# A change to a kernel

A Trainium2 kernel in Tile. Each change is traced through the code before it is run; then its result is given, and at the end why.

## The inputs

From the reference program:

~~~python
D_MODEL = 1024
BATCH = 1
SEQ = 256
DEPTH = 2
HGRN_HEADS = 8
HGRN_EXPAND = 128
HGRN_VDIM = 128
HGRN_KEY_WIDTH = HGRN_HEADS * HGRN_EXPAND
HGRN_VAL_WIDTH = HGRN_HEADS * HGRN_VDIM
HGRN_SCALE = HGRN_EXPAND ** -0.5
CHUNK = 64
F_MIN = 1e-6
CONV_CH = D_MODEL
CONV_K = 3
D_FF = 2816
N_EXPERTS = 8
TOP_K = 2
EPS = 1e-6
N_DENSE = (DEPTH + 1) // 2
N_MOE = DEPTH // 2
IN_SPLITS = (HGRN_KEY_WIDTH, HGRN_KEY_WIDTH, HGRN_VAL_WIDTH, HGRN_VAL_WIDTH,
             CONV_CH, CONV_CH, CONV_CH, D_MODEL, D_MODEL)
IN_WIDTH = sum(IN_SPLITS)
kernel_name = "hgrn2_shortconv_gated_merge_moe"
_drawn_inputs = setup_inputs
def setup_inputs(seed: int = 0) -> dict:
    key = jax.random.key(seed)
    ks = jax.random.split(key, 20)
    nrm = lambda k, shape, fan_in: jax.random.normal(k, shape, jnp.float32) * (fan_in ** -0.5)
    gain = lambda k, shape: 1.0 + 0.05 * jax.random.normal(k, shape, jnp.float32)
    return {
        "x": jax.random.normal(ks[0], (BATCH, SEQ, D_MODEL), jnp.float32),
        "w_in": nrm(ks[1], (DEPTH, D_MODEL, IN_WIDTH), D_MODEL),
        "lower_bounds": 0.1 * jax.random.normal(ks[2], (DEPTH, HGRN_KEY_WIDTH), jnp.float32),
        "hgrn_norm_w": gain(ks[3], (DEPTH, HGRN_VDIM)),
        "conv_w": nrm(ks[4], (DEPTH, CONV_K, CONV_CH), CONV_K),
        "w_proj_hgrn": nrm(ks[5], (DEPTH, HGRN_VAL_WIDTH, D_MODEL), HGRN_VAL_WIDTH),
        "w_proj_conv": nrm(ks[6], (DEPTH, CONV_CH, D_MODEL), CONV_CH),
        "w_out": nrm(ks[7], (DEPTH, D_MODEL, D_MODEL), D_MODEL),
        "norm_mix": gain(ks[8], (DEPTH, D_MODEL)),
        "norm_ffn": gain(ks[9], (DEPTH, D_MODEL)),
        "dense_w1": nrm(ks[10], (N_DENSE, D_MODEL, D_FF), D_MODEL),
        "dense_w3": nrm(ks[11], (N_DENSE, D_MODEL, D_FF), D_MODEL),
        "dense_w2": nrm(ks[12], (N_DENSE, D_FF, D_MODEL), D_FF),
        "router_w": nrm(ks[13], (N_MOE, D_MODEL, N_EXPERTS), D_MODEL),
        "expert_w1": nrm(ks[14], (N_MOE, N_EXPERTS, D_MODEL, D_FF), D_MODEL),
        "expert_w3": nrm(ks[15], (N_MOE, N_EXPERTS, D_MODEL, D_FF), D_MODEL),
        "expert_w2": nrm(ks[16], (N_MOE, N_EXPERTS, D_FF, D_MODEL), D_FF),
        "final_norm": gain(ks[17], (D_MODEL,)),
    }
def setup_inputs(seed=0):
    import zlib
    import numpy as np
    out = dict(_drawn_inputs(seed))
    spreads = {}
    factors = {'lower_bounds': 4.987}
    for name, (base, spread) in spreads.items():
        noise = np.random.default_rng([zlib.crc32(name.encode()), seed]).standard_normal(out[name].shape)
        drawn = base * np.exp(spread * noise) if base else spread * noise
        out[name] = __import__('jax').numpy.asarray(drawn.astype(out[name].dtype))
    for name, factor in factors.items():
        out[name] = (out[name] * factor).astype(out[name].dtype)
    return out
~~~

## The kernel

This version passes the check below.

~~~python
from contextlib import ExitStack, nullcontext
import concourse.bass as bass
import concourse.tile as tile
from concourse import mybir
from concourse._compat import with_exitstack
from concourse.masks import make_identity
F32 = mybir.dt.float32
F32R = mybir.dt.float32r
I32 = mybir.dt.int32
AF = mybir.ActivationFunctionType
ALU = mybir.AluOpType
AX = mybir.AxisListType
D = 1024
KT = D // 128
S = 256
TT = S // 128
H = 8
NL = 2
FF = 2816
NE = 8
EPS = 1e-6
F_MIN = 1e-6
QSCALE = 128 ** -0.5
FCH = [(c, min(512, FF - c)) for c in range(0, FF, 512)]
@with_exitstack
def trunk_kernel(ctx: ExitStack, tc: tile.TileContext, x, w_in, lower_bounds, hgrn_norm_w, conv_w,
                 w_proj_hgrn, w_proj_conv, w_out, norm_mix, norm_ffn, dense_w1, dense_w3,
                 dense_w2, router_w, expert_w1, expert_w3, expert_w2, final_norm, out):
    nc = tc.nc
    PS = bass.MemoryType.PSUM
    consts = ctx.enter_context(tc.tile_pool(name="consts", bufs=1))
    raws = ctx.enter_context(tc.tile_pool(name="raws", bufs=4))
    his = ctx.enter_context(tc.tile_pool(name="his", bufs=3))
    los = ctx.enter_context(tc.tile_pool(name="los", bufs=2))
    big = ctx.enter_context(tc.tile_pool(name="big", bufs=1))
    small = ctx.enter_context(tc.tile_pool(name="small", bufs=2))
    psum = ctx.enter_context(tc.tile_pool(name="psum", bufs=2, space=PS))
    def bc_row(ap1d, n):
        return bass.AP(tensor=ap1d.tensor, offset=ap1d.offset, ap=[[0, 128], [1, n]])
    def split(src, hi, lo):
        nc.scalar.activation(hi, src, AF.Copy)
        nc.vector.tensor_tensor(lo, src, hi.bitcast(F32), op=ALU.subtract)
    ring = {"raw": [None], "lo": [None], "once": [], "n": {"raw": 0, "lo": 0}, "fine": 0, "order": []}
    def from_ring(kind, pool, shape, dt):
        if kind == "raw" and ring["once"]:
            tag = ring["once"].pop(0)
        else:
            slots_ = ring[kind]
            tag = slots_[ring["n"][kind] % len(slots_)]
            ring["n"][kind] += 1
        if tag is None:
            return pool.tile(shape, dt, tag=kind, name="w" + kind)
        return big.tile(shape, dt, tag=tag, name="w" + kind)
    def wload(src2d, k0, nk, c0, ncol):
        ap = src2d[k0 * 128:(k0 + nk) * 128, c0:c0 + ncol].rearrange("(k p) c -> p k c", p=128)
        r = from_ring("raw", raws, [128, nk, ncol], F32)
        nc.sync.dma_start(r, ap)
        hi = his.tile([128, nk, ncol], F32R, tag="hi", name="whi")
        lo = from_ring("lo", los, [128, nk, ncol], F32R)
        order = ring["order"].pop(0) if ring["order"] else (None, None)
        step = 512 if ring["fine"] else nk * ncol
        ring["fine"] = max(ring["fine"] - 1, 0)
        rf, hf, lf = (a.rearrange("p k c -> p (k c)") for a in (r, hi, lo))
        for k in range(0, nk * ncol, step):
            ks = slice(k, k + step)
            with behind(order[0]):
                nc.scalar.activation(hf[:, ks], rf[:, ks], AF.Copy)
            with behind(order[1]):
                nc.vector.tensor_tensor(lf[:, ks], rf[:, ks], hf[:, ks].bitcast(F32), op=ALU.subtract)
        return hi, lo
    def behind(ins):
        return nullcontext() if ins is None else tc.issue_after(ins.ins)
    def ORDER(a, d):
        return [(None, None), (None, None), (None, d), (a, d)]
    beside = []
    def tick():
        while beside:
            try:
                next(beside[0])
                return
            except StopIteration:
                beside.pop(0)
    def flush(left=0):
        while len(beside) > left:
            tick()
    def mm_cols(src2d, c0, ncol, hh, hl):
        nct = ncol // 128
        ps = psum.tile([128, nct, S], F32, tag="mm", name="psb")
        nh = (KT * ncol + 2047) // 2048
        per = KT // nh
        for half in range(nh):
            wh, wl = wload(src2d, half * per, per, c0, ncol)
            for k in range(per):
                kt = half * per + k
                for ct in range(nct):
                    cs = slice(ct * 128, ct * 128 + 128)
                    first = kt == 0 and ct % 2 == 0
                    last = kt == KT - 1
                    o = ps[:, ct, :]
                    nc.tensor.matmul(o, wh[:, k, cs], hh[:, kt, :], start=first, stop=False,
                                     skip_group_check=True)
                    nc.tensor.matmul(o, wh[:, k, cs], hl[:, kt, :], start=False, stop=False,
                                     skip_group_check=True)
                    nc.tensor.matmul(o, wl[:, k, cs], hh[:, kt, :], start=False, stop=last,
                                     skip_group_check=True)
            tick()
        return ps
    def mm_toks(src2d, c0, hh, hl):
        ps = psum.tile([128, TT, 512], F32, tag="mm", name="psa")
        for half in range(2):
            wh, wl = wload(src2d, half * 4, 4, c0, 512)
            for k in range(4):
                kt = half * 4 + k
                for t in range(TT):
                    ts = slice(t * 128, t * 128 + 128)
                    o = ps[:, t, :]
                    nc.tensor.matmul(o, hh[:, kt, ts], wh[:, k, :], start=kt == 0, stop=False)
                    nc.tensor.matmul(o, hh[:, kt, ts], wl[:, k, :], start=False, stop=False)
                    nc.tensor.matmul(o, hl[:, kt, ts], wh[:, k, :], start=False, stop=kt == KT - 1)
            tick()
        return ps
    xt = consts.tile([128, TT, D], F32, name="xt")
    xsrc = x[0].rearrange("(t p) d -> p t d", p=128)
    prow = consts.tile([104, 128], F32, name="prow")
    nc.sync.dma_start(xt[:, 0, :], xsrc[:, 0, :])
    nc.sync.dma_start(xt[:, 1, :], xsrc[:, 1, :])
    LB, CONV, MIX, FFN_, FIN = 0, 16, 64, 80, 96
    nc.sync.dma_start(prow[LB:CONV, :], lower_bounds.rearrange("l (h k) -> (l h) k", k=128))
    nc.sync.dma_start(prow[CONV:MIX, :], conv_w.rearrange("l j (c p) -> (l j c) p", p=128))
    nc.sync.dma_start(prow[MIX:FFN_, :], norm_mix.rearrange("l (c p) -> (l c) p", p=128))
    nc.sync.dma_start(prow[FFN_:FIN, :], norm_ffn.rearrange("l (c p) -> (l c) p", p=128))
    nc.sync.dma_start(prow[FIN:104, :], final_norm.rearrange("(c p) -> c p", p=128))
    ident = consts.tile([128, 128], F32, name="ident")
    make_identity(nc, ident)
    mhalf = consts.tile([128, 2 * H], F32, name="mhalf")
    nc.vector.memset(mhalf, -0.5)
    msq = consts.tile([128, 2, TT], F32, name="msq")
    rstd = consts.tile([128, TT], F32, name="rstd")
    def square(t, dh, junk):
        cs = slice(dh * 512, dh * 512 + 512)
        nc.scalar.activation(junk[:, t, cs], xt[:, t, cs], AF.Square, scale=1.0 / 32,
                             accum_out=msq[:, dh, t:t + 1])
    def make_rstd():
        nc.vector.scalar_tensor_tensor(rstd, msq[:, 0, :], EPS, msq[:, 1, :], op0=ALU.add, op1=ALU.add)
        nc.gpsimd.tensor_tensor(rstd, rstd, mhalf[:, 0:TT], op=ALU.pow)
    def big8(tag, shape, dt=F32):
        return big.tile(shape, dt, tag=tag, name=tag)
    def normed(h):
        ring["fine"] = 4
        make_rstd()
        d = nc.vector.tensor_scalar(h[:, 0, :], xt[:, 0, :], rstd[:, 0:1], None, op0=ALU.mult)
        a = nc.scalar.activation(h[:, 1, :], xt[:, 1, :], AF.Copy, scale=rstd[:, 1:2])
        ring["order"] = ORDER(a, d)
    h0 = big8("tokA", [128, TT, D])
    for t in range(TT):
        for dh in range(2):
            square(t, dh, h0)
    normed(h0)
    pcp = psum.tile([128, 512], F32, tag="o", name="pcp")
    nc.tensor.transpose(pcp[:, 0:104], prow, ident[0:104, 0:104])
    pcol = consts.tile([128, 104], F32, name="pcol")
    nc.vector.tensor_copy(pcol, pcp[:, 0:104])
    def to_cols(src, tags, w=None):
        hh, hl = (big8(tag, [128, KT, S], F32R) for tag in tags)
        for j in range(KT // 2):
            ps = psum.tile([128, 2, S], F32, tag="so"[j % 2], name="pst")
            for i in range(2):
                kt = 2 * j + i
                for t in range(TT):
                    nc.tensor.transpose(ps[:, i, t * 128:t * 128 + 128],
                                        src[:, t, kt * 128:kt * 128 + 128], ident)
            if w is None:
                split(ps, hh[:, 2 * j:2 * j + 2, :], hl[:, 2 * j:2 * j + 2, :])
            else:
                for i in range(2):
                    kt = 2 * j + i
                    scaled_split(ps[:, i, :], pcol[:, w + kt:w + kt + 1], hh[:, kt, :], hl[:, kt, :])
        return hh, hl
    def scaled_split(src, wcol, hi, lo):
        nc.scalar.activation(hi, src, AF.Copy, scale=wcol)
        return nc.vector.scalar_tensor_tensor(lo, src, wcol, hi.bitcast(F32), op0=ALU.mult, op1=ALU.subtract)
    mix0 = to_cols(h0, ("hlA", "hlB"), MIX)
    lb = consts.tile([128, NL, H], F32, name="lb")
    om = consts.tile([128, NL, H], F32, name="om")
    l0, l1 = pcol[:, 0:8], pcol[:, 8:16]
    sm = consts.tile([128, 6, H], F32, name="sm")
    mx, e0, e1, sinv, s0, s1 = (sm[:, i, :] for i in range(6))
    nc.vector.tensor_tensor(mx, l0, l1, op=ALU.max)
    nc.vector.tensor_tensor(e0, l0, mx, op=ALU.subtract)
    nc.vector.tensor_tensor(e1, l1, mx, op=ALU.subtract)
    nc.scalar.activation(sm[:, 1:3, :], sm[:, 1:3, :], AF.Exp)
    nc.vector.tensor_tensor(sinv, e0, e1, op=ALU.add)
    nc.vector.reciprocal(sinv, sinv)
    nc.vector.tensor_tensor(s0, e0, sinv, op=ALU.mult)
    nc.vector.tensor_tensor(s1, e1, sinv, op=ALU.mult)
    nc.vector.tensor_tensor(lb[:, 0, :], s0, s0, op=ALU.subtract)
    nc.vector.tensor_tensor(lb[:, 1, :], s0, s1, op=ALU.add)
    nc.vector.tensor_tensor(lb[:, 1, :], lb[:, 1, :], s0, op=ALU.subtract)
    nc.vector.tensor_scalar(om, lb, -1.0, 1.0, op0=ALU.mult, op1=ALU.add)
    lt = consts.tile([128, NE, NE], F32, name="lt")
    nc.gpsimd.memset(lt, 1.0)
    nc.gpsimd.affine_select(out=lt, in_=lt, pattern=[[1, NE], [-1, NE]], compare_op=ALU.is_ge,
                            fill=0.0, base=-1, channel_multiplier=0)
    up = consts.tile([128, 128], F32, name="up")
    nc.gpsimd.memset(up, 1.0)
    nc.gpsimd.affine_select(out=up, in_=up, pattern=[[1, 128]], compare_op=ALU.is_ge, fill=0.0,
                            base=-1, channel_multiplier=-1)
    ones = consts.tile([128, 128], F32, name="ones")
    nc.gpsimd.memset(ones, 1.0)
    iota = consts.tile([128, 128], F32, name="iota")
    nc.gpsimd.iota(iota, pattern=[[1, 128]], base=0, channel_multiplier=0,
                   allow_small_or_imprecise_dtypes=True)
    bmask = consts.tile([128, 32, 4], F32, name="bmask")
    nc.gpsimd.memset(bmask, 1.0)
    nc.gpsimd.affine_select(out=bmask, in_=bmask, pattern=[[-4, 32], [0, 4]], compare_op=ALU.is_ge,
                            fill=0.0, base=0, channel_multiplier=1)
    nc.gpsimd.affine_select(out=bmask, in_=bmask, pattern=[[4, 32], [1, 4]], compare_op=ALU.is_ge,
                            fill=0.0, base=0, channel_multiplier=-1)
    levels = [4, 8, 16, 32, 64]
    masks = {}
    for m in levels[:3]:
        mk = consts.tile([128, 64 // m, m], F32, name=f"mask{m}")
        nc.gpsimd.memset(mk, 1.0)
        nc.gpsimd.affine_select(out=mk, in_=mk, pattern=[[-2 * m, 64 // m], [0, m]],
                                compare_op=ALU.is_ge, fill=0.0, base=0, channel_multiplier=1)
        nc.gpsimd.affine_select(out=mk, in_=mk, pattern=[[2 * m, 64 // m], [0, m]],
                                compare_op=ALU.is_ge, fill=0.0, base=m - 1, channel_multiplier=-1)
        masks[m] = mk
    def scores(fc, kk, qq, st):
        mul = lambda o, a, b: nc.vector.tensor_tensor(o, a, b, op=ALU.mult)
        rc = big8("bu", [128, 2, 1024])
        for g in range(2):
            fl, kf, qf = (a[g].rearrange("p h t -> p (h t)") for a in (fc, kk, qq))
            f4, k4, q4, r4 = (a.rearrange("p (b r) -> p b r", r=4) for a in (fl, kf, qf, rc[:, g]))
            mul(f4[:, :, 0], f4[:, :, 0], f4[:, :, 1])
            mul(f4[:, :, 3], f4[:, :, 3], f4[:, :, 2])
            yield
            nc.vector.reciprocal(r4[:, 0:128, 1:4], f4[:, 0:128, 1:4])
            yield
            nc.vector.reciprocal(r4[:, 128:256, 1:4], f4[:, 128:256, 1:4])
            yield
            mul(k4[:, :, 0], k4[:, :, 0], f4[:, :, 1])
            mul(k4[:, :, 2:4], k4[:, :, 2:4], r4[:, :, 2:4])
            mul(q4[:, :, 0], q4[:, :, 0], r4[:, :, 1])
            mul(q4[:, :, 2:4], q4[:, :, 2:4], f4[:, :, 2:4])
            yield
            for t in range(TT):
                ts = slice(t * 128, t * 128 + 128)
                ps = psum.tile([128, 4, 128], F32, tag="s", name="psd")
                for i in range(4):
                    nc.tensor.matmul(ps[:, i, :], kk[g][:, i, ts], qq[g][:, i, ts], start=i == 0, stop=True,
                                     skip_group_check=True)
                for i in range(4):
                    nc.vector.copy_predicated(st[g][t][:, i, :].rearrange("p (b r) -> p b r", r=4),
                                              bmask.bitcast(I32),
                                              ps[:, i, :].rearrange("p (b r) -> p b r", r=4))
            mul(k4, k4, f4[:, :, 3:4].to_broadcast([128, 256, 4]))
            mul(q4, q4, f4[:, :, 0:1].to_broadcast([128, 256, 4]))
            mul(f4[:, :, 0:1], f4[:, :, 0:1], f4[:, :, 3:4])
            yield
            for m in levels:
                nb = 64 // m
                for t in range(TT):
                    ps = psum.tile([128, 4, nb, m], F32, tag="s", name="psl")
                    qv = qq[g][:, :, t * 128:t * 128 + 128].rearrange("p h (b r) -> p h b r", r=2 * m)
                    sv = st[g][t].rearrange("p h (b r) -> p h b r", r=2 * m)
                    if m >= 32:
                        for b in range(nb):
                            rows = slice(2 * m * b, 2 * m * b + m)
                            for i in range(4):
                                nc.tensor.matmul(ps[rows, i, b, :], kk[g][:, i, t * 128 + 2 * m * b:t * 128 + 2 * m * b + m],
                                                 qv[:, i, b, m:2 * m], start=i == 0, stop=True,
                                                 skip_group_check=True)
                            nc.scalar.activation(sv[rows, :, b, m:2 * m], ps[rows, :, b, :], AF.Copy)
                        continue
                    for i in range(4):
                        nc.tensor.matmul(ps[:, i], kk[g][:, i, t * 128:t * 128 + 128],
                                         qv[:, i, :, m:2 * m], start=i == 0, stop=True,
                                         skip_group_check=True)
                    for i in range(4):
                        nc.vector.copy_predicated(sv[:, i, :, m:2 * m], masks[m].bitcast(I32), ps[:, i])
                n2 = 1024 // (2 * m)
                tv, kv, qv = (a.rearrange("p (b r) -> p b r", r=2 * m) for a in (fl, kf, qf))
                ta, tb = tv[:, :, 0:1], tv[:, :, m:m + 1]
                mul(kv[:, :, 0:m], kv[:, :, 0:m], tb.to_broadcast([128, n2, m]))
                mul(qv[:, :, m:2 * m], qv[:, :, m:2 * m], ta.to_broadcast([128, n2, m]))
                if m < 64:
                    mul(ta, ta, tb)
                yield
            ps = psum.tile([128, 4, 128], F32, tag="s", name="psx")
            for i in range(4):
                nc.tensor.matmul(ps[:, i, :], kk[g][:, i, 0:128], qq[g][:, i, 128:256], start=i == 0, stop=True,
                                 skip_group_check=True)
            nc.scalar.activation(st[g][2], ps, AF.Copy)
            yield
    def readout(st, v, gw, on):
        oss = small.tile([128, TT * H], F32, tag="oss", name="oss")
        orr = small.tile([128, TT * H], F32, tag="orr", name="orr")
        for t in range(TT):
            for g in range(2):
                ps = psum.tile([128, 4, 128], F32, tag="o", name="pso")
                for i in range(4):
                    hs = slice((g * 4 + i) * 128, (g * 4 + i) * 128 + 128)
                    if t == 0:
                        nc.tensor.matmul(ps[:, i, :], st[g][0][:, i, :], v[:, 0, hs], start=i == 0,
                                         stop=True, skip_group_check=True)
                    else:
                        nc.tensor.matmul(ps[:, i, :], st[g][2][:, i, :], v[:, 0, hs], start=i == 0,
                                         stop=False, skip_group_check=True)
                        nc.tensor.matmul(ps[:, i, :], st[g][1][:, i, :], v[:, 1, hs], start=False,
                                         stop=True, skip_group_check=True)
                c0 = t * H + g * 4
                for i in range(4):
                    hs = slice((g * 4 + i) * 128, (g * 4 + i) * 128 + 128)
                    nc.scalar.activation(on[:, t, hs], ps[:, i, :], AF.Square,
                                         accum_out=oss[:, c0 + i:c0 + i + 1])
                r = orr[:, c0:c0 + 4]
                nc.vector.tensor_scalar(r, oss[:, c0:c0 + 4], 1.0 / 128, EPS, op0=ALU.mult, op1=ALU.add)
                nc.gpsimd.tensor_tensor(r, r, mhalf[:, 0:4], op=ALU.pow)
                yield
                for i in range(4):
                    hs = slice((g * 4 + i) * 128, (g * 4 + i) * 128 + 128)
                    nc.vector.scalar_tensor_tensor(on[:, t, hs], ps[:, i, :], orr[:, c0 + i:c0 + i + 1],
                                                   gw[:, t, hs], op0=ALU.mult, op1=ALU.mult)
    moe_ps, last = {}, {}
    def route(l, half):
        if half == 0:
            rw = consts.tile([128, KT, NE], F32, name="rw")
            nc.gpsimd.dma_start(rw, router_w[l // 2].rearrange("(k p) e -> p k e", p=128))
            w = FFN_ + 8 * l
            nc.vector.tensor_tensor(rw, rw, pcol[:, w:w + KT, None].to_broadcast([128, KT, NE]), op=ALU.mult)
            moe_ps["rw"] = rw
            moe_ps["hc"] = big8("tokB", [128, KT, S])
            moe_ps["pl"] = psum.tile([128, TT, NE], F32, tag="o", name="pl")
        rw, hc, pl = moe_ps["rw"], moe_ps["hc"], moe_ps["pl"]
        for jj in range(half * 2, half * 2 + 2):
            ps = psum.tile([128, 2, S], F32, tag="s", name="pst")
            for i in range(2):
                kt = 2 * jj + i
                for t in range(TT):
                    nc.tensor.transpose(ps[:, i, t * 128:t * 128 + 128],
                                        xt[:, t, kt * 128:kt * 128 + 128], ident)
            if jj % 2 == 0:
                nc.scalar.activation(hc[:, 2 * jj:2 * jj + 2, :], ps, AF.Copy)
            else:
                nc.vector.tensor_copy(hc[:, 2 * jj:2 * jj + 2, :], ps)
        yield
        for kt in range(half * 4, half * 4 + 4):
            for t in range(TT):
                nc.tensor.matmul(pl[:, t, :], hc[:, kt, t * 128:t * 128 + 128], rw[:, kt, :],
                                 start=kt == 0 and t == 0, stop=kt == KT - 1, skip_group_check=True)
    def mixer(l):
        wi = w_in[l]
        if l == 0:
            hh, hl = mix0
        else:
            h = big8("tokA", [128, TT, D])
            normed(h)
            hh, hl = to_cols(h, ("hlA", "hlB"), MIX + 8 * l)
        col = lambda s, c: s * D + c * 512
        fall = big8("fc", [128, 2, 4, S])
        kall = big8("kk", [128, 2, 4, S])
        qall = big8("qq", [128, 2, 4, S])
        fc, kk, qq = ([a[:, g] for g in range(2)] for a in (fall, kall, qall))
        for g in range(2):
            ps = mm_cols(wi, col(1, g), 512, hh, hl)
            f, k = fc[g], kk[g]
            nc.scalar.activation(f, ps, AF.Sigmoid)
            nc.scalar.activation(k, ps, AF.Sigmoid, scale=-1.0)
            for i in range(4):
                hd = g * 4 + i
                nc.vector.tensor_scalar(f[:, i, :], f[:, i, :], om[:, l, hd:hd + 1], lb[:, l, hd:hd + 1],
                                        op0=ALU.mult, op1=ALU.add)
                nc.vector.tensor_scalar(k[:, i, :], k[:, i, :], om[:, l, hd:hd + 1], None, op0=ALU.mult)
            nc.vector.tensor_scalar(f, f, F_MIN, None, op0=ALU.max)
        for g in range(2):
            ps = mm_cols(wi, col(0, g), 512, hh, hl)
            nc.scalar.activation(qq[g], ps, AF.Silu)
            nc.vector.tensor_scalar(qq[g], qq[g], QSCALE, None, op0=ALU.mult)
        st = [[big.tile([128, 4, 128], F32, tag=f"st{g}{p}", name="st") for p in range(3)]
              for g in range(2)]
        for g in range(2):
            for p in range(2):
                nc.gpsimd.memset(st[g][p], 0.0)
        beside.append(scores(fc, kk, qq, st))
        v = big8("v", [128, TT, D])
        for g in range(2):
            ps = mm_toks(wi, col(2, g), hh, hl)
            nc.scalar.activation(v[:, :, g * 512:g * 512 + 512], ps, AF.Copy)
        gw = big8("tokB", [128, TT, D])
        hw = small.tile([128, 128], F32, tag="hw", name="hw", bufs=1)
        nc.gpsimd.dma_start(hw, bc_row(hgrn_norm_w[l], 128))
        for g in range(2):
            ps = mm_toks(wi, col(3, g), hh, hl)
            nc.scalar.activation(gw[:, :, g * 512:g * 512 + 512], ps, AF.Silu)
        gw3 = gw.rearrange("p t (h e) -> p (t h) e", e=128)
        nc.vector.tensor_tensor(gw3, gw3, hw[:, None, :].to_broadcast([128, TT * H, 128]), op=ALU.mult)
        sg = {}
        for s in (7, 8):
            sg[s] = big8(f"sg{s}", [128, KT, S])
            for g in range(2):
                ps = mm_cols(wi, col(s, g), 512, hh, hl)
                nc.scalar.activation(sg[s][:, g * 4:g * 4 + 4, :], ps, AF.Sigmoid)
        on = big8("tokA", [128, TT, D])
        beside.append(readout(st, v, gw, on))
        bu = big8("bu", [128, KT, S])
        for g in range(2):
            ps = mm_cols(wi, col(4, g), 512, hh, hl)
            nc.scalar.activation(bu[:, g * 4:g * 4 + 4, :], ps, AF.Copy)
        for g in range(2):
            ps = mm_cols(wi, col(6, g), 512, hh, hl)
            gs = slice(g * 4, g * 4 + 4)
            nc.vector.tensor_tensor(bu[:, gs, :], bu[:, gs, :], ps, op=ALU.mult)
        flush(1)
        cv = big8("fc", [128, KT, S])
        for ct in range(KT):
            wc = lambda j: pcol[:, CONV + (l * 3 + j) * 8 + ct:CONV + 1 + (l * 3 + j) * 8 + ct]
            nc.vector.tensor_scalar(cv[:, ct, :], bu[:, ct, :], wc(2), None, op0=ALU.mult)
            nc.vector.scalar_tensor_tensor(cv[:, ct, 1:S], bu[:, ct, 0:S - 1], wc(1), cv[:, ct, 1:S],
                                           op0=ALU.mult, op1=ALU.add)
            nc.vector.scalar_tensor_tensor(cv[:, ct, 2:S], bu[:, ct, 0:S - 2], wc(0), cv[:, ct, 2:S],
                                           op0=ALU.mult, op1=ALU.add)
        ych, ycl = (big8(tag, [128, KT, S], F32R) for tag in ("hlC", "hlD"))
        for g in range(2):
            ps = mm_cols(wi, col(5, g), 512, hh, hl)
            gs = slice(g * 4, g * 4 + 4)
            nc.vector.tensor_tensor(cv[:, gs, :], cv[:, gs, :], ps, op=ALU.mult)
            split(cv[:, gs, :], ych[:, gs, :], ycl[:, gs, :])
        for g in range(2):
            ps = mm_cols(w_proj_conv[l], g * 512, 512, ych, ycl)
            gs = slice(g * 4, g * 4 + 4)
            nc.vector.tensor_tensor(sg[8][:, gs, :], sg[8][:, gs, :], ps, op=ALU.mult)
            if g == 0:
                flush()
                oh, ol = to_cols(on, ("hlA", "hlB"))
        mh, ml = (big8(tag, [128, KT, S], F32R) for tag in ("hlC", "hlD"))
        for g in range(2):
            ps = mm_cols(w_proj_hgrn[l], g * 512, 512, oh, ol)
            for i in range(2):
                gs = slice(g * 4 + i * 2, g * 4 + i * 2 + 2)
                nc.vector.tensor_tensor(sg[7][:, gs, :], sg[7][:, gs, :], ps[:, i * 2:i * 2 + 2, :], op=ALU.mult)
                nc.vector.tensor_tensor(sg[7][:, gs, :], sg[7][:, gs, :], sg[8][:, gs, :], op=ALU.add)
                split(sg[7][:, gs, :], mh[:, gs, :], ml[:, gs, :])
        junk = big8("tokA", [128, TT, D])
        for g in range(2):
            ps = mm_toks(w_out[l], g * 512, mh, ml)
            cs = slice(g * 512, g * 512 + 512)
            for t in range(TT):
                nc.vector.tensor_tensor(xt[:, t, cs], xt[:, t, cs], ps[:, t, :], op=ALU.add)
                square(t, g, junk)
            if l % 2 == 1:
                beside.append(route(l, g))
        flush()
    def dense(l):
        h = big8("tokA", [128, TT, D])
        normed(h)
        hh, hl = to_cols(h, ("hlA", "hlB"), FFN_ + 8 * l)
        j = l // 2
        ys = [psum.tile([128, 512], F32, tag="o" if i < 2 else "s", name="y") for i in range(4)]
        pend = None
        def down(c0, n, ah, al):
            nt = n // 128
            parts = [(0, 512, 4), (512, 512, 4)] if n == 512 else [(0, 1024, nt)]
            for d0, dn, _ in parts:
                wh, wl = wload(dense_w2[j], c0 // 128, nt, d0, dn)
                for k in range(nt):
                    for t in range(TT):
                        ts = slice(t * 128, t * 128 + 128)
                        for dh in range(dn // 512):
                            o = ys[t * 2 + d0 // 512 + dh]
                            ds_ = slice(dh * 512, dh * 512 + 512)
                            first = c0 == 0 and k == 0
                            last = c0 + n == FF and k == nt - 1
                            nc.tensor.matmul(o, ah[:, k, ts], wh[:, k, ds_], start=first, stop=False)
                            nc.tensor.matmul(o, ah[:, k, ts], wl[:, k, ds_], start=False, stop=False)
                            nc.tensor.matmul(o, al[:, k, ts], wh[:, k, ds_], start=False, stop=last)
        for ci, (c0, n) in enumerate(FCH):
            nt = n // 128
            pa = mm_cols(dense_w1[j], c0, n, hh, hl)
            sa = big8(("fc", "kk")[ci % 2], [128, nt, S])
            nc.scalar.activation(sa, pa, AF.Silu)
            pb = mm_cols(dense_w3[j], c0, n, hh, hl)
            nc.vector.tensor_tensor(sa, sa, pb, op=ALU.mult)
            ah = big8(("qq", "v")[ci % 2], [128, nt, S], F32R)
            al = big8(("bu", "sg7")[ci % 2], [128, nt, S], F32R)
            split(sa, ah, al)
            if pend is not None:
                down(*pend)
            pend = (c0, n, ah, al)
        down(*pend)
        junk = big8("tokA", [128, TT, D])
        for t in range(TT):
            for dh in range(2):
                cs = slice(dh * 512, dh * 512 + 512)
                nc.vector.tensor_tensor(xt[:, t, cs], xt[:, t, cs], ys[t * 2 + dh], op=ALU.add)
                square(t, dh, junk)
    def moe(l):
        j = l // 2
        ring["fine"] = 4
        make_rstd()
        ring["once"] = ["fc", "qq", "v", "sg8"] + [None] * 4 + ["hlC", "hlD", "tokA"]
        ring["raw"] = ["sg8"] + [None] * 4 + ["hlC", "hlD"]
        ring["lo"] = [None] * 2 + ["tokB"]
        ring["n"] = {"raw": 0, "lo": 0}
        lg = consts.tile([128, TT, NE], F32, name="lg")
        nc.vector.tensor_tensor(lg, moe_ps["pl"], rstd[:, :, None].to_broadcast([128, TT, NE]), op=ALU.mult)
        rank = consts.tile([128, TT, NE], F32, name="rank")
        gt = consts.tile([128, TT, NE, NE], F32, name="gt")
        eq = consts.tile([128, TT, NE, NE], F32, name="eq")
        a = lg[:, :, None, :].to_broadcast([128, TT, NE, NE])
        b = lg[:, :, :, None].to_broadcast([128, TT, NE, NE])
        nc.vector.tensor_tensor(gt, a, b, op=ALU.is_gt)
        nc.vector.tensor_tensor(eq, a, b, op=ALU.is_equal)
        nc.vector.tensor_tensor(eq, eq, lt[:, None].to_broadcast([128, TT, NE, NE]), op=ALU.mult)
        nc.vector.tensor_tensor(gt, gt, eq, op=ALU.add)
        nc.vector.tensor_reduce(rank, gt, axis=AX.X, op=ALU.add)
        s1 = consts.tile([128, TT, NE], F32, name="sel1")
        s2 = consts.tile([128, TT, NE], F32, name="sel2")
        sel = consts.tile([128, TT, NE], F32, name="sel")
        d_sel = nc.vector.tensor_scalar(sel, rank, 2.0, None, op0=ALU.is_lt)
        pp = psum.tile([128, 3, NE], F32, tag="o", name="pp")
        nc.tensor.matmul(pp[:, 0, :], up, sel[:, 0, :], start=True, stop=True, skip_group_check=True)
        nc.tensor.matmul(pp[:, 1, :], ones, sel[:, 0, :], start=False, stop=False, skip_group_check=True)
        nc.tensor.matmul(pp[:, 1, :], up, sel[:, 1, :], start=False, stop=True, skip_group_check=True)
        nc.tensor.matmul(pp[:, 2, :], ones, sel[:, 0, :], start=False, stop=False, skip_group_check=True)
        nc.tensor.matmul(pp[:, 2, :], ones, sel[:, 1, :], start=False, stop=True, skip_group_check=True)
        posm = consts.tile([128, TT, NE], F32, name="posm")
        nc.vector.scalar_tensor_tensor(posm, pp[:, 0:2, :], 1.0, sel, op0=ALU.add, op1=ALU.mult)
        nc.vector.tensor_scalar(posm, posm, -1.0, None, op0=ALU.add)
        hh, hl = (big8(tag, [128, TT, D], F32R) for tag in ("hlA", "hlB"))
        for t in range(TT):
            a_hn = nc.scalar.activation(hh[:, t, :], xt[:, t, :], AF.Copy, scale=rstd[:, t:t + 1])
            with behind(d_sel):
                nc.vector.scalar_tensor_tensor(hl[:, t, :], xt[:, t, :], rstd[:, t:t + 1],
                                               hh[:, t, :].bitcast(F32), op0=ALU.mult, op1=ALU.subtract)
        cnt = consts.tile([128, 1], F32, name="cnt")
        cnti = consts.tile([128, 1], I32, name="cnti")
        tmp = consts.tile([128, TT, NE], F32, name="rtmp")
        top = consts.tile([128, 2, TT], F32, name="top")
        mx2 = consts.tile([128, TT], F32, name="mx2")
        gates = consts.tile([128, TT, NE], F32, name="gates")
        def make_gates():
            for i, s in enumerate((s1, s2)):
                nc.vector.tensor_tensor(tmp, lg, s, op=ALU.mult)
                nc.vector.tensor_reduce(top[:, i, :], tmp, axis=AX.X, op=ALU.add)
            nc.vector.tensor_tensor(mx2, top[:, 0, :], top[:, 1, :], op=ALU.max)
            for i in range(2):
                nc.vector.tensor_tensor(top[:, i, :], top[:, i, :], mx2, op=ALU.subtract)
            nc.scalar.activation(top, top, AF.Exp)
            nc.vector.tensor_tensor(mx2, top[:, 0, :], top[:, 1, :], op=ALU.add)
            nc.vector.reciprocal(mx2, mx2)
            for i in range(2):
                nc.vector.tensor_tensor(top[:, i, :], top[:, i, :], mx2, op=ALU.mult)
            for t in range(TT):
                nc.vector.tensor_scalar(gates[:, t, :], s1[:, t, :], top[:, 0, t:t + 1], None, op0=ALU.mult)
                nc.vector.scalar_tensor_tensor(gates[:, t, :], s2[:, t, :], top[:, 1, t:t + 1], gates[:, t, :],
                                               op0=ALU.mult, op1=ALU.add)
        def late():
            nc.vector.tensor_scalar(s1, rank, 0.0, None, op0=ALU.is_equal)
            nc.vector.tensor_scalar(s2, rank, 1.0, None, op0=ALU.is_equal)
            make_gates()
            nc.vector.tensor_reduce(cnt, pp[:, 2, :], axis=AX.X, op=ALU.max)
            nc.vector.tensor_copy(cnti, cnt)
        def slots(base):
            P2 = big8("sg7", [128, TT, NE, 128], F32R)
            P = [P2[:, t] for t in range(TT)]
            def hot(e2):
                for t in range(TT):
                    for e in (2 * e2, 2 * e2 + 1):
                        d = nc.vector.tensor_scalar(P[t][:, e, :], iota, float(base), posm[:, t, e:e + 1],
                                                    op0=ALU.add, op1=ALU.is_equal)
                return d
            def hot_t():
                PT = big8("v", [128, NE, S], F32R)
                for e2 in range(NE // 2):
                    ps = psum.tile([128, 2, S], F32, tag="s", name="ppt")
                    for i in range(2):
                        for t in range(TT):
                            nc.tensor.transpose(ps[:, i, t * 128:t * 128 + 128],
                                                P[t][:, 2 * e2 + i, :].bitcast(F32), ident)
                    nc.scalar.activation(PT[:, 2 * e2:2 * e2 + 2, :], ps, AF.Copy)
                return PT
            def gather(e2):
                xh = big8(("bu", "fc")[e2 % 2], [128, KT, 256], F32R)
                xl = big8(("kk", "qq")[e2 % 2], [128, KT, 256], F32R)
                for jj in range(KT // 2):
                    ps = psum.tile([128, 2, 256], F32, tag="so"[jj % 2] if e2 == 0 else "s", name="pg")
                    for i in range(2):
                        dsl = slice((2 * jj + i) * 128, (2 * jj + i) * 128 + 128)
                        n = 0
                        for t in range(TT):
                            for part in (hh, hl):
                                nc.tensor.matmul(ps[:, i, :], part[:, t, dsl], P[t][:, 2 * e2:2 * e2 + 2, :],
                                                 start=n == 0 and i == 0, stop=n == 3, skip_group_check=True)
                                n += 1
                    for i in range(2):
                        kt = 2 * jj + i
                        w = FFN_ + 8 * l + kt
                        last["gather"] = scaled_split(ps[:, i, :], pcol[:, w:w + 1], xh[:, kt, :], xl[:, kt, :])
                return xh, xl
            def up_proj(src, c0, n, o, xh, xl, es):
                nh = (KT * n + 2047) // 2048
                per = KT // nh
                for half in range(nh):
                    wh, wl = wload(src, half * per, per, c0, n)
                    for k in range(per):
                        kt = half * per + k
                        nc.tensor.matmul(o, xh[:, kt, es], wh[:, k, :], start=kt == 0, stop=False)
                        nc.tensor.matmul(o, xh[:, kt, es], wl[:, k, :], start=False, stop=False)
                        nc.tensor.matmul(o, xl[:, kt, es], wh[:, k, :], start=False, stop=kt == KT - 1)
            def turn(e, c0, n, ci, sa, ys):
                nt = n // 128
                ps = psum.tile([128, nt, 128], F32, tag="s", name="pta")
                for k in range(nt):
                    nc.tensor.transpose(ps[:, k, :], sa[:, k * 128:k * 128 + 128], ident)
                ah = big.tile([128, nt, 128], F32R, tag=f"st{ci % 2}1", name="ahe")
                al = big.tile([128, nt, 128], F32R, tag=f"st{ci % 2}2", name="ale")
                split(ps, ah, al)
                return e, c0, n, ah, al, ys
            def down(e, c0, n, ah, al, ys, PT):
                nt = n // 128
                if e == NE - 1 and c0 + n == FF:
                    ring["fine"] = 3
                for d0, dn in ([(0, 512), (512, 512)] if n == 512 else [(0, 1024)]):
                    wh, wl = wload(expert_w2[j, e], c0 // 128, nt, d0, dn)
                    for dh in range(dn // 512):
                        for k in range(nt):
                            o = ys[d0 // 512 + dh]
                            ds_ = slice(dh * 512, dh * 512 + 512)
                            first = c0 == 0 and k == 0
                            end = c0 + n == FF and k == nt - 1
                            nc.tensor.matmul(o, ah[:, k, :], wh[:, k, ds_], start=first, stop=False)
                            nc.tensor.matmul(o, ah[:, k, :], wl[:, k, ds_], start=False, stop=False)
                            nc.tensor.matmul(o, al[:, k, :], wh[:, k, ds_], start=False, stop=end)
                if c0 + n == FF:
                    if e == NE - 1:
                        junk = big8("kk", [128, TT, D])
                    yhl = big8("tokA", [128, 2, D], F32R)
                    yh, yl = yhl[:, 0], yhl[:, 1]
                    for dh in range(2):
                        cs = slice(dh * 512, dh * 512 + 512)
                        split(ys[dh], yh[:, cs], yl[:, cs])
                        for t in range(TT):
                            ps = psum.tile([128, 512], F32, tag="s", name="psc")
                            pt = PT[:, e, t * 128:t * 128 + 128]
                            nc.tensor.matmul(ps, pt, yh[:, cs], start=True, stop=False)
                            nc.tensor.matmul(ps, pt, yl[:, cs], start=False, stop=True)
                            nc.vector.scalar_tensor_tensor(xt[:, t, cs], ps, gates[:, t, e:e + 1],
                                                           xt[:, t, cs], op0=ALU.mult, op1=ALU.add)
                            if e == NE - 1:
                                square(t, dh, junk)
            pend = None
            PT = None
            d_hot = hot(0)
            if base == 0:
                ring["order"] = ORDER(a_hn, d_hot)
            nxt = gather(0)
            d_gather = last["gather"]
            for e in range(NE):
                if e % 2 == 0:
                    xh, xl = nxt
                es = slice((e % 2) * 128, (e % 2) * 128 + 128)
                ys = [psum.tile([128, 512], F32, tag="o", name="ye") for _ in range(2)]
                for ci, (c0, n) in enumerate(FCH):
                    ab = psum.tile([128, 2, 512], F32, tag="mm", name="ab")
                    up_proj(expert_w1[j, e], c0, n, ab[:, 0, 0:n], xh, xl, es)
                    if e == 0 and ci == 0:
                        with behind(d_gather):
                            for e2 in range(1, NE // 2):
                                hot(e2)
                            if base == 0:
                                late()
                    if e == 0 and ci == 3:
                        PT = hot_t()
                    if pend is not None:
                        pend = turn(*pend)
                    up_proj(expert_w3[j, e], c0, n, ab[:, 1, 0:n], xh, xl, es)
                    if e % 2 == 1 and e + 1 < NE and ci == 2:
                        nxt = gather(e // 2 + 1)
                    if pend is not None:
                        down(*pend, PT)
                    sa = big.tile([128, n], F32, tag=f"st{ci % 2}0", name="sae")
                    nc.scalar.activation(sa, ab[:, 0, 0:n], AF.Silu)
                    nc.vector.tensor_tensor(sa, sa, ab[:, 1, 0:n], op=ALU.mult)
                    pend = (e, c0, n, ci, sa, ys)
            down(*turn(*pend), PT)
        slots(0)
        n_max = nc.values_load(cnti[0:1, 0:1], min_val=0, max_val=S)
        with tc.If(n_max > 128):
            slots(128)
    for l in range(NL):
        mixer(l)
        if l % 2 == 0:
            dense(l)
        else:
            moe(l)
    fin = big8("tokA", [128, TT, D])
    wb = psum.tile([128, KT, 128], F32, tag="mm", name="wb")
    for c in range(KT):
        nc.tensor.matmul(wb[:, c, :], ident[0:104, FIN + c:FIN + c + 1].to_broadcast([104, 128]), prow,
                         start=c % 4 == 0, stop=True, skip_group_check=True)
    wb = wb.rearrange("p c k -> p (c k)")
    make_rstd()
    osrc = out[0].rearrange("(t p) d -> p t d", p=128)
    for t in range(TT):
        for dh in range(2):
            cs = slice(dh * 512, dh * 512 + 512)
            nc.vector.tensor_tensor(fin[:, t, cs], xt[:, t, cs], wb[:, cs], op=ALU.mult)
    for dh in range(2):
        cs = slice(dh * 512, dh * 512 + 512)
        nc.vector.tensor_scalar(fin[:, 0, cs], fin[:, 0, cs], rstd[:, 0:1], None, op0=ALU.mult)
        nc.scalar.activation(fin[:, 1, cs], fin[:, 1, cs], AF.Copy, scale=rstd[:, 1:2])
        for t in range(TT):
            nc.sync.dma_start(osrc[:, t, cs], fin[:, t, cs])
_INS = ['x', 'w_in', 'lower_bounds', 'hgrn_norm_w', 'conv_w', 'w_proj_hgrn', 'w_proj_conv', 'w_out',
        'norm_mix', 'norm_ffn', 'dense_w1', 'dense_w3', 'dense_w2', 'router_w', 'expert_w1',
        'expert_w3', 'expert_w2', 'final_norm']
_OUTS = [((1, 256, 1024), 'float32')]
def kernel(**inputs):
    import numpy as _np
    import concourse.bacc as _bacc
    import concourse.tile as _tile
    from concourse import mybir as _mybir
    from concourse.bass_utils import run_bass_kernel_spmd as _run
    nc = _bacc.Bacc("TRN2", target_bir_lowering=False, num_devices=1)
    arrays, args = {}, []
    for name in _INS:
        a = _np.ascontiguousarray(inputs[name])
        arrays[f"in_{name}_dram"] = a
        args.append(nc.dram_tensor(f"in_{name}_dram", a.shape, _mybir.dt.from_np(a.dtype), kind="ExternalInput").ap())
    for i, (shape, dtype) in enumerate(_OUTS):
        dt = _mybir.dt.from_np(_np.dtype(dtype))
        args.append(nc.dram_tensor(f"out_{i}_dram", shape, dt, kind="ExternalOutput").ap())
    with _tile.TileContext(nc) as tc:
        trunk_kernel(tc, *args)
    r = _run(nc, [arrays], core_ids=[0])
    got = tuple(r.results[0][f"out_{i}_dram"] for i in range(len(_OUTS)))
    return got[0]
~~~

## The check

Each version is built for the chip and then run in the instruction-level simulator with its race detector on. The run must end, and the outputs must be finite and agree with the reference within bounds. A version can fail by a data race, a semaphore race, a deadlock, NaN or inf, wrong values, a read of memory that it has not written, or a refusal by the build. The simulator fills memory that was never written with NaN and refuses most reads of bytes that still belong to an earlier tile. Tile gives a tile its slot at its first write; tiles of one tag take their slots in the order in which the code first writes them, while other ready work may be reordered; a deadlock over slots is found when the kernel is built.

## Change 1, to the kernel above

~~~diff
--- before.py
+++ after.py
@@ -210,6 +210,8 @@
     iota = consts.tile([128, 128], F32, name="iota")
     nc.gpsimd.iota(iota, pattern=[[1, 128]], base=0, channel_multiplier=0,
                    allow_small_or_imprecise_dtypes=True)
+    wbf = consts.tile([128, D], F32, name="wbf")
+    nc.gpsimd.dma_start(wbf, bc_row(final_norm, D))
     bmask = consts.tile([128, 32, 4], F32, name="bmask")
     nc.gpsimd.memset(bmask, 1.0)
     nc.gpsimd.affine_select(out=bmask, in_=bmask, pattern=[[-4, 32], [0, 4]], compare_op=ALU.is_ge,
@@ -331,8 +333,12 @@
             nc.vector.tensor_tensor(rw, rw, pcol[:, w:w + KT, None].to_broadcast([128, KT, NE]), op=ALU.mult)
             moe_ps["rw"] = rw
             moe_ps["hc"] = big8("tokB", [128, KT, S])
+            wb = big8("bu", [128, D])
+            nc.gpsimd.dma_start(wb, bc_row(norm_ffn[l], D))
+            moe_ps["wb"] = wb
+            moe_ps["xw"] = big8("kk", [128, TT, D])
             moe_ps["pl"] = psum.tile([128, TT, NE], F32, tag="o", name="pl")
-        rw, hc, pl = moe_ps["rw"], moe_ps["hc"], moe_ps["pl"]
+        rw, hc, pl, wb, xw = (moe_ps[n] for n in ("rw", "hc", "pl", "wb", "xw"))
         for jj in range(half * 2, half * 2 + 2):
             ps = psum.tile([128, 2, S], F32, tag="s", name="pst")
             for i in range(2):
@@ -344,6 +350,9 @@
                 nc.scalar.activation(hc[:, 2 * jj:2 * jj + 2, :], ps, AF.Copy)
             else:
                 nc.vector.tensor_copy(hc[:, 2 * jj:2 * jj + 2, :], ps)
+        cs = slice(half * 512, half * 512 + 512)
+        for t in range(TT):
+            nc.vector.tensor_tensor(xw[:, t, cs], xt[:, t, cs], wb[:, cs], op=ALU.mult)
         yield
         for kt in range(half * 4, half * 4 + 4):
             for t in range(TT):
@@ -498,15 +507,15 @@
         j = l // 2
         ring["fine"] = 4
         make_rstd()
-        ring["once"] = ["fc", "qq", "v", "sg8"] + [None] * 4 + ["hlC", "hlD", "tokA"]
+        ring["once"] = (["fc", "qq", "v", "sg8"] + [None] * 4 + ["hlC", "hlD", "tokA"]) * 2
         ring["raw"] = ["sg8"] + [None] * 4 + ["hlC", "hlD"]
         ring["lo"] = [None] * 2 + ["tokB"]
         ring["n"] = {"raw": 0, "lo": 0}
         lg = consts.tile([128, TT, NE], F32, name="lg")
         nc.vector.tensor_tensor(lg, moe_ps["pl"], rstd[:, :, None].to_broadcast([128, TT, NE]), op=ALU.mult)
         rank = consts.tile([128, TT, NE], F32, name="rank")
-        gt = consts.tile([128, TT, NE, NE], F32, name="gt")
-        eq = consts.tile([128, TT, NE, NE], F32, name="eq")
+        gt = big8("st00", [128, TT, NE, NE])
+        eq = big8("st01", [128, TT, NE, NE])
         a = lg[:, :, None, :].to_broadcast([128, TT, NE, NE])
         b = lg[:, :, :, None].to_broadcast([128, TT, NE, NE])
         nc.vector.tensor_tensor(gt, a, b, op=ALU.is_gt)
@@ -529,9 +538,10 @@
         nc.vector.tensor_scalar(posm, posm, -1.0, None, op0=ALU.add)
         hh, hl = (big8(tag, [128, TT, D], F32R) for tag in ("hlA", "hlB"))
         for t in range(TT):
-            a_hn = nc.scalar.activation(hh[:, t, :], xt[:, t, :], AF.Copy, scale=rstd[:, t:t + 1])
+            xw = moe_ps["xw"]
+            a_hn = nc.scalar.activation(hh[:, t, :], xw[:, t, :], AF.Copy, scale=rstd[:, t:t + 1])
             with behind(d_sel):
-                nc.vector.scalar_tensor_tensor(hl[:, t, :], xt[:, t, :], rstd[:, t:t + 1],
+                nc.vector.scalar_tensor_tensor(hl[:, t, :], xw[:, t, :], rstd[:, t:t + 1],
                                                hh[:, t, :].bitcast(F32), op0=ALU.mult, op1=ALU.subtract)
         cnt = consts.tile([128, 1], F32, name="cnt")
         cnti = consts.tile([128, 1], I32, name="cnti")
@@ -584,19 +594,19 @@
                 xh = big8(("bu", "fc")[e2 % 2], [128, KT, 256], F32R)
                 xl = big8(("kk", "qq")[e2 % 2], [128, KT, 256], F32R)
                 for jj in range(KT // 2):
-                    ps = psum.tile([128, 2, 256], F32, tag="so"[jj % 2] if e2 == 0 else "s", name="pg")
-                    for i in range(2):
-                        dsl = slice((2 * jj + i) * 128, (2 * jj + i) * 128 + 128)
-                        n = 0
-                        for t in range(TT):
-                            for part in (hh, hl):
+                    for part, x_ in ((hh, xh), (hl, xl)):
+                        tag = "so"[part is hl] if e2 == 0 else "s"
+                        ps = psum.tile([128, 2, 256], F32, tag=tag, name="pg")
+                        for i in range(2):
+                            dsl = slice((2 * jj + i) * 128, (2 * jj + i) * 128 + 128)
+                            for t in range(TT):
                                 nc.tensor.matmul(ps[:, i, :], part[:, t, dsl], P[t][:, 2 * e2:2 * e2 + 2, :],
-                                                 start=n == 0 and i == 0, stop=n == 3, skip_group_check=True)
-                                n += 1
-                    for i in range(2):
-                        kt = 2 * jj + i
-                        w = FFN_ + 8 * l + kt
-                        last["gather"] = scaled_split(ps[:, i, :], pcol[:, w:w + 1], xh[:, kt, :], xl[:, kt, :])
+                                                 start=t == 0 and i == 0, stop=t == 1, skip_group_check=True)
+                        dst = x_[:, 2 * jj:2 * jj + 2, :]
+                        if part is hh:
+                            nc.scalar.activation(dst, ps, AF.Copy)
+                        else:
+                            last["gather"] = nc.vector.tensor_copy(dst, ps)
                 return xh, xl
             def up_proj(src, c0, n, o, xh, xl, es):
                 nh = (KT * n + 2047) // 2048
@@ -695,22 +705,13 @@
         else:
             moe(l)
     fin = big8("tokA", [128, TT, D])
-    wb = psum.tile([128, KT, 128], F32, tag="mm", name="wb")
-    for c in range(KT):
-        nc.tensor.matmul(wb[:, c, :], ident[0:104, FIN + c:FIN + c + 1].to_broadcast([104, 128]), prow,
-                         start=c % 4 == 0, stop=True, skip_group_check=True)
-    wb = wb.rearrange("p c k -> p (c k)")
     make_rstd()
     osrc = out[0].rearrange("(t p) d -> p t d", p=128)
     for t in range(TT):
         for dh in range(2):
             cs = slice(dh * 512, dh * 512 + 512)
-            nc.vector.tensor_tensor(fin[:, t, cs], xt[:, t, cs], wb[:, cs], op=ALU.mult)
-    for dh in range(2):
-        cs = slice(dh * 512, dh * 512 + 512)
-        nc.vector.tensor_scalar(fin[:, 0, cs], fin[:, 0, cs], rstd[:, 0:1], None, op0=ALU.mult)
-        nc.scalar.activation(fin[:, 1, cs], fin[:, 1, cs], AF.Copy, scale=rstd[:, 1:2])
-        for t in range(TT):
+            nc.vector.scalar_tensor_tensor(fin[:, t, cs], xt[:, t, cs], rstd[:, t:t + 1], wbf[:, cs],
+                                           op0=ALU.mult, op1=ALU.mult)
             nc.sync.dma_start(osrc[:, t, cs], fin[:, t, cs])
 _INS = ['x', 'w_in', 'lower_bounds', 'hgrn_norm_w', 'conv_w', 'w_proj_hgrn', 'w_proj_conv', 'w_out',
         'norm_mix', 'norm_ffn', 'dense_w1', 'dense_w3', 'dense_w2', 'router_w', 'expert_w1',
~~~

### Trace

1. The diff, hunk by hunk.
- Hunk 1: new `wbf` [128,1024] fp32 in `consts`, filled by a GpSimd broadcast DMA of `final_norm`.
- Hunk 2: `route` half 0 creates `wb` (tag bu, DMA of `norm_ffn[l]`) and `xw` (tag kk).
- Hunk 3: each half writes `xw[:, t, cs] = xt * wb` on VectorE.
- Hunk 4: `ring["once"]` goes from 11 to 22 entries; `gt`, `eq` move to tags st00, st01.
- Hunk 5: `hh`, `hl` are built from `xw`.
- Hunk 6: `gather` uses separate PSUM tiles for `hh` and `hl`, copied out without scaling.
- Hunk 7: the PSUM `wb` is removed; `fin` comes from one `scalar_tensor_tensor` with `wbf`.

2. Space. `wbf` adds 4096 bytes per partition. `gt` and `eq` are 2·8·8·4 = 512 bytes each and leave `consts`: net +3072. Totals per partition:
- raws 4×8, his 3×8, los 2×8 KiB = 73728.
- `big`: tokA, tokB, hlA, hlB, hlC, hlD, fc, kk, qq, v, bu, sg7, sg8 = 13×8 KiB, plus six st tags ×2 KiB = 118784.
- `consts` after the change: xt 8192, wbf 4096, prow/ident/up/ones/iota/bmask 3072, pcol 416, lt 256, masks 768, rw 256, sm 192, ten 64-byte tiles plus lb/om about 800, the tiny ones about 256. About 18300.
- `small`: oss, orr 2×64 each, hw 512 = 768.
Sum: about 211600 bytes. The Trainium skill, page "SBUF — State Buffer", gives about 208 KiB usable, 212992 bytes. The margin is about 1400 bytes, and the exact padding per tile is not printed. It fits narrowly on this count.

3. `wb` on tag bu. The earlier tile of the tag is the mixer's `bu`, last read by the convolution. `route(l, 0)` first runs at the first `tick()` inside `mm_toks` for g=1, long after that. The next bu tile is `xh` of `gather(0)`, and `wb` is last read in half 1, before it. No cycle here.

4. `xw` writes. Half 0 starts during g=1, after g=0 added into `xt[:, t, 0:512]`. `route(l, 1)` is appended after the g=1 adds and runs in `flush()`. Both halves of `xw` therefore see the final `xt`, and all 2×1024 columns are written before `moe` reads them. Tag kk passes from `kall` to `xw` to `xl` of `gather(0)`. `xw` is read only to build `hh`/`hl`, which the gather matmuls need anyway, so the release precedes the write of `xl`.

5. `gt`/`eq` on st00/st01. These follow the mixer's `st[0][0]`, `st[0][1]`, finished in `readout`. The next users are `sa` (st00) and `ah` (st01), after the routing reduce that last reads `gt`. 512 bytes fit the 2 KiB slots.

6. `gather` values. Each `ps` is [128,2,256] fp32, one bank. `start` is true only at t=0, i=0. The Trainium skill, page "PSUM — Partial Sum Buffer", states that the first flag clears the written-bits of the whole bank, so i=1, t=0 overwrites and t=1 accumulates. `P` is one-hot, so each column receives one token's `hh` or `hl` value. The weight now enters through `xw`, so the product x·w·rstd is unchanged. For e2=0, `"so"[False]` is s and `"so"[True]` is o. The o tiles come after `pl` and `pp`; `pp` stays live until `late()`, which leaves one o slot rotating, and each pg tile is freed by its copy. For e2>0 all tiles use s, two slots, freed in turn. VectorE writes `xl` as F32R, the same engine and dtype as in `scaled_split`.

7. The `once` list, counted against the `wload` calls. For n=512 `up_proj` has nh = (8·512+2047)//2048 = 2 loads, and `down` has two parts. Expert 0:
- ci=0: w1 loads 0,1; w3 loads 2,3; no `down` since `pend` is None.
- ci=1: w1 4,5; w3 6,7; down 8,9.
- ci=2: w1 10,11; w3 12,13; down 14,15.
- ci=3: w1 16,17; then `hot_t()`; w3 18,19; down 20,21.
Doubled list: 0 fc, 1 qq, 2 v, 3 sg8, 4–7 raws, 8 hlC, 9 hlD, 10 tokA, 11 fc, 12 qq, 13 v, 14 sg8, 15–18 raws, 19 hlC, 20 hlD, 21 tokA.

8. Does any second-round entry hit a live tile?
- fc (11) and qq (12): `gather(0)` uses bu and kk. `gather(1)` takes fc and qq at e=1, ci=2, far later. Raw tiles are freed after their split. Clear.
- v (13): created at ci=2. `PT` on tag v is created at ci=3, after load 17. The order is raw 13 then `PT`, and raw 13 is released by its split, which needs nothing from `PT`. Had v fallen after load 17, it would have waited on `PT`, read until expert 7, and deadlocked. It does not.
- sg8, hlC, hlD: also in the steady ring, with no other user in `moe`.
- tokA (21): at ci=3. The first `yhl` on tokA is made in `down` of the last chunk of expert 0, at e=1, ci=0, after load 21. Raw 21 is released by its split.
All 22 entries are popped inside expert 0 of `slots(0)`, so `slots(128)` sees an empty list, as before. Every raw tile is at most 2048 fp32 = 8 KiB, the slot size.

9. The `If` block. `slots(128)` reads `hh`, `hl`, `posm`, `gates`, all written earlier. `xw` is not read there, so reuse of kk is harmless.

10. The tail. `wbf[p, d] = final_norm[d]` on all 128 partitions through the step-0 source; the Trainium skill, page "DMA: Bandwidth & Descriptors", allows a repeating source. The leading dim is 128 and the last dim contiguous. `fin = (xt·rstd)·wbf` equals the old product. All operands are SBUF from partition 0. `rstd` is written by `make_rstd()` just above; each DMA out reads the slice just written. The removed matmuls took an mm slot and ordered nothing else; `prow` rows 96–103 are still loaded and transposed, and are now unused.

11. Neighbours on GpSimd: the `wb` DMA waits for the bu slot, already free. The `rw` DMA before it is independent of it.

12. Weighing. No race, stale read or slot cycle follows from the trace. The riskiest new access is the second raw tile on tag v, closed by `if e == 0 and ci == 3: PT = hot_t()` coming after load 13. The remaining risk is SBUF space, within about 1.4 KiB of the limit on the count of step 2. The forecast is a pass, with a build refusal for space as the next most likely outcome.

Verdict before the run: it passes the check (chance of passing: 72 in 100).

### Result

The version passed the check.

## Why change 1 passed

A near version deadlocked:

~~~text
DeadlockException: Deadlock detected!
Tile ab_13782 (needed by I-13724, BassTileConditionalBlock from kernel.py::702) is waiting for a slot of tag 'mm' of pool 'psum' (bufs=2); only 1 of that tag's slots is held (by wb_13701), but this control-flow block can't start until as many are free as its body uses.
If the tiles on a line above must be live at the same time, raise bufs= for their tag or give some of them another tag.
  line 743, in kernel: with _tile.TileContext(nc) as tc:
~~~

From that version to this one:

~~~diff
--- before.py
+++ after.py
@@ -211,4 +211,6 @@
     nc.gpsimd.iota(iota, pattern=[[1, 128]], base=0, channel_multiplier=0,
                    allow_small_or_imprecise_dtypes=True)
+    wbf = consts.tile([128, D], F32, name="wbf")
+    nc.gpsimd.dma_start(wbf, bc_row(final_norm, D))
     bmask = consts.tile([128, 32, 4], F32, name="bmask")
     nc.gpsimd.memset(bmask, 1.0)
@@ -513,6 +515,6 @@
         nc.vector.tensor_tensor(lg, moe_ps["pl"], rstd[:, :, None].to_broadcast([128, TT, NE]), op=ALU.mult)
         rank = consts.tile([128, TT, NE], F32, name="rank")
-        gt = consts.tile([128, TT, NE, NE], F32, name="gt")
-        eq = consts.tile([128, TT, NE, NE], F32, name="eq")
+        gt = big8("st00", [128, TT, NE, NE])
+        eq = big8("st01", [128, TT, NE, NE])
         a = lg[:, :, None, :].to_broadcast([128, TT, NE, NE])
         b = lg[:, :, :, None].to_broadcast([128, TT, NE, NE])
@@ -694,9 +696,4 @@
             down(*turn(*pend), PT)
         slots(0)
-        wb = psum.tile([128, KT, 128], F32, tag="mm", name="wb")
-        for c in range(KT):
-            nc.tensor.matmul(wb[:, c, :], ident[0:104, FIN + c:FIN + c + 1].to_broadcast([104, 128]), prow,
-                             start=c % 4 == 0, stop=True, skip_group_check=True)
-        last["wb"] = wb.rearrange("p c k -> p (c k)")
         n_max = nc.values_load(cnti[0:1, 0:1], min_val=0, max_val=S)
         with tc.If(n_max > 128):
@@ -709,5 +706,4 @@
             moe(l)
     fin = big8("tokA", [128, TT, D])
-    wb = last["wb"]
     make_rstd()
     osrc = out[0].rearrange("(t p) d -> p t d", p=128)
@@ -715,10 +711,6 @@
         for dh in range(2):
             cs = slice(dh * 512, dh * 512 + 512)
-            nc.vector.tensor_tensor(fin[:, t, cs], xt[:, t, cs], wb[:, cs], op=ALU.mult)
-    for dh in range(2):
-        cs = slice(dh * 512, dh * 512 + 512)
-        nc.vector.tensor_scalar(fin[:, 0, cs], fin[:, 0, cs], rstd[:, 0:1], None, op0=ALU.mult)
-        nc.scalar.activation(fin[:, 1, cs], fin[:, 1, cs], AF.Copy, scale=rstd[:, 1:2])
-        for t in range(TT):
+            nc.vector.scalar_tensor_tensor(fin[:, t, cs], xt[:, t, cs], rstd[:, t:t + 1], wbf[:, cs],
+                                           op0=ALU.mult, op1=ALU.mult)
             nc.sync.dma_start(osrc[:, t, cs], fin[:, t, cs])
 _INS = ['x', 'w_in', 'lower_bounds', 'hgrn_norm_w', 'conv_w', 'w_proj_hgrn', 'w_proj_conv', 'w_out',
~~~

The weakest place is `with tc.If(n_max > 128):`. The rule comes from the message: where a tag's slots are held only by tiles that the body does not use, the block cannot start until as many slots of that tag are free as its body uses. The body of `slots(128)` rotates `ab = psum.tile([128, 2, 512], F32, tag="mm", name="ab")` in a pool with `bufs=2`.

The near version wrote `wb` on tag mm between `slots(0)` and the `If`, and read it through `wb = last["wb"]` only after the block. So `wb_13701` held one mm slot until after the block, while `ab_13782`, needed by I-13724, waited for a slot. The message ends at the `TileContext` line: Tile found the deadlock while building, so no program was produced.

This version keeps the final weight in `wbf = consts.tile([128, D], F32, name="wbf")`, an SBUF tile whose tag the body never uses. It is filled by DMA long before the tail reads `wbf[:, cs]`. No mm tile lives across the block. The original kernel has the same `wb` matmuls, but they stand after `moe`, so `wb` takes its slot only after the block.

The `wbf` tile costs 4096 bytes per partition. The build accepted it. The pass is a simulator result and settles nothing about the chip.

The trace in hindsight. The forecast was right. Steps 7 and 8 (load 13 on tag v precedes `hot_t()`) and step 10 decided it.

Step 9 checked only what the `If` body reads. It never asked which tags hold slots across the block, which is the hazard the near version shows. None of the tags on which the body makes new tiles holds one here.

Step 2 is false in "ten 64-byte tiles plus lb/om about 800". There are nine (`mhalf`, `lg`, `rank`, `s1`, `s2`, `sel`, `posm`, `tmp`, `gates`), which gives 704 bytes with `lb` and `om`. Its "tiny ones about 256" are six tiles (`msq`, `rstd`, `cnt`, `cnti`, `top`, `mx2`) that hold 56 bytes before padding. Step 2 also rested on unprinted padding and an approximate limit. The result settles that doubt: it fits.

Step 6 is false in "each column receives one token's `hh` or `hl` value". A slot that no token fills has an all-zero column in `P` and receives zero, as in the original kernel.

To carry over. When a change places a tile before a `tc.If` and reads it after the block, list the tags that the body uses and check that the tile holds no slot the body needs. A value kept across the block that the body does not use belongs on a tag the body does not use, unless that tag still has as many free slots as the body uses.
